# A change to a kernel

A Trainium2 kernel in raw Bass. Each change is traced through the code before it is run; then its result is given, and at the end why.

## The inputs

From the reference program:

~~~python
D_MODEL = 2048
BATCH = 1
SEQ = 256
DEPTH = 1
PLE_DIM = 256
MIX_WIDTH = D_MODEL
LRU_WIDTH = MIX_WIDTH // 2
LRU_BLOCKS = 16
LRU_BLOCK_DIM = LRU_WIDTH // LRU_BLOCKS
CONV_WIDTH = 4
LRU_C = 8.0
HEAD_DIM = 64
N_HEADS = (MIX_WIDTH - LRU_WIDTH) // HEAD_DIM
N_KV = 4
HEADS_PER_KV = N_HEADS // N_KV
KV_W = N_KV * HEAD_DIM
CMP_LEN = 32
CMP_STRIDE = 16
CMP_HIDDEN = 256
SEL_BLOCK = 64
N_SELECT = 16
N_LOCAL_FORCED = 2
WINDOW = 512
Q_BLOCK = 128
SEL_Q_CHUNK = 32
N_BUCKETS = 32
MAX_DISTANCE = 128
D_FF = 4 * D_MODEL
NORM_EPS = 1e-6
NEG_INF = -1e30
FORCE_SCORE = 1e4
IN_SIZES = (LRU_WIDTH, LRU_WIDTH, N_HEADS * HEAD_DIM, KV_W, KV_W, KV_W, KV_W, KV_W, KV_W, 3 * N_HEADS)
IN_DIM = sum(IN_SIZES)
SPLIT_POINTS = tuple(int(v) for v in np.cumsum(IN_SIZES)[:-1])
DEPTH_2 = 2
N_EVEN = (DEPTH_2 + 1) // 2
N_ODD = DEPTH_2 // 2
SB_HEADS = 8
SB_HEAD_DIM = 128
SB_WIDTH = SB_HEADS * SB_HEAD_DIM
SB_BLOCK = 128
GLA_HEADS = 8
GLA_DK = 64
GLA_DV = 128
GLA_GATE_RANK = 16
def setup_inputs(seed=0):
    out = dict(first_inputs(seed))
    for name, value in second_inputs(seed + 1).items():
        if name != "x":
            out[name + "_2"] = value
    return out
def setup_inputs(seed=0):
    import zlib
    import numpy as np
    out = dict(_drawn_inputs(seed))
    spreads = {}
    factors = {'lru_ba': 8.0,
     'lru_bx': 8.0,
     'cmp_pe_k': 4.219,
     'b_gate_2': 2.683,
     'gla_norm_gain_2': 8.0,
     's5_lambda_re_2': 8.0,
     's5_b_re_2': 2.994,
     's5_b_im_2': 3.067,
     's5_c_re_2': 2.982,
     's5_c_im_2': 3.005}
    for name, (base, spread) in spreads.items():
        noise = np.random.default_rng([zlib.crc32(name.encode()), seed]).standard_normal(out[name].shape)
        drawn = base * np.exp(spread * noise) if base else spread * noise
        out[name] = __import__('jax').numpy.asarray(drawn.astype(out[name].dtype))
    for name, factor in factors.items():
        out[name] = (out[name] * factor).astype(out[name].dtype)
    return out
~~~

## The kernel

This version passes the check below. Parts that the changes do not touch are left out, as marked.

~~~python
import numpy as np
import math
from contextlib import ExitStack
import concourse.bass as bass
from concourse import mybir
F32 = mybir.dt.float32
FR = mybir.dt.float32r
ALU = mybir.AluOpType
ACT = mybir.ActivationFunctionType
AX = mybir.AxisListType
P = 128
T = 256
D = 2048
DT = D // P
HALF = 8
EPS = 1e-6
KB = 1024
LT = 8
NH, NG, HD = 16, 4, 64
# ... lines 20 to 42 left out
    at, table = 0, {}
# ... lines 44 to 56 left out
def build(nc, plan, x_t, stream, columns, p_t, lru_w, onehot, rel_bias, toeplitz, sb_mask, gla_masks,
          gate_up, s5_b, s5_c, out):
    PH, NPAIRS = phases(plan)
    sems = {}
    ctx = ExitStack()
    def sem(name):
        if name not in sems:
            sems[name] = ctx.enter_context(nc.semaphore(name))
        return sems[name]
    BASE = 16640
    def at(name, kib, shape, dtype=F32):
        return nc.alloc_sbuf_tensor_at(name, shape, dtype, offset=BASE + int(kib * KB))
    res = at("res", 0, [P, DT, T])
    act = at("act", 16, [P, DT, 2 * T], FR)
    w_raw = at("w_raw", 48, [P, 4, HALF * P])
    w_hi = at("w_hi", 64, [P, 4, HALF * P], FR)
    w_lo = at("w_lo", 80, [P, 4, HALF * P], FR)
    low = at("low", 96, [P, 2, T])
    ev = at("ev", 98, [P, 2, T])
    fv = at("fv", 100, [P, 2, T])
    sg = at("sg", 102, [P, 2, T])
    rms = at("rms", 104, [P, T])
    ssum = at("ssum", 105, [P, T])
    rstd = at("rstd", 106, [P, T])
    cols = at("cols", 107, [P, NCOL])
# ... lines 82 to 87 stand in the diff
    neg_upper = at("neg_upper", 112.25, [P, P])
    A = 112.75
    z = at("z", A, [P, 50, T])
    lru_x = at("lru_x", A + 38, [P, LT, T])
# ... lines 92 to 110 left out
    lru_n = at("lru_n", A + 78, [P, LT, T])
    pt_cmp = at("pt_cmp", A + 46, [NCMP, 2, 2, T])
    stat = at("stat", A + 50, [P, 256])
    bias = at("bias", 16, [P, NH, 384])
# ... lines 115 to 122 stand in the diff
    zs = at("zs", A + 62, [P, 2, 2, 384])
    se = at("se", A + 68, [P, 2, 2, 384])
    sp = at("sp", A + 74, [P, 2, 384])
    sw = at("sw", A + 77, [P, 2, 384])
# ... lines 127 to 165 left out
    def col(name, n=None):
        a, b = COL[name]
        return cols[:, a:b] if n is None else cols[:, a + n:a + n + 1]
    def gain2(layer, which):
        return lambda k: col("norms2", 64 * layer + 16 * which + k)
    bank = [ctx.enter_context(nc.psum_tensor(f"bank{w}", [P, 512], F32)) for w in range(2)]
# ... lines 172 to 188 left out
    NORM = {n: k for k, n in enumerate(order)}
    acts = [n for n in ["in1", "out1", "mlp", "gate", "in2", "out2", "ffn0", "glu", "ffn1"]
            if n in ("mlp", "ffn0", "ffn1") and n in plan
            or n in ("in1", "out1") and "mix1" in plan or n == "gate" and "ple" in plan
            or n in ("in2", "out2") and "mix2" in plan or n == "glu" and "s5" in plan]
    ACTS = {n: k for k, n in enumerate(acts)}
    adds = [n for n in ["post1", "post_mlp", "gate", "post2", "post_ffn0", "post_s5", "post_ffn1"]
            if n in NORM or n == "gate" and "ple" in plan]
    ADDS = {n: DT * (k + 1) for k, n in enumerate(adds)}
    before = {"in1": 0, "mlp": ADDS.get("post1", 0), "gate": ADDS.get("post_mlp", 0),
              "in2": ADDS.get("gate", 0), "ffn0": ADDS.get("post2", 0), "s5": ADDS.get("post_ffn0", 0),
# ... lines 200 to 206 stand in the diff
    SQUARED, n_ = {}, 0
    for name_ in order:
        if not name_.startswith("post"):
            SQUARED[name_] = n_
            n_ += 8 if name_ in ("lru", "nsa") else DT
    YSQ = {name_: k * (2 * (DT - 1) + 1) for k, name_ in enumerate(POSTS)}
    GROUPS, f_no, y_no = [], 0, 0
    for s, sizes, tag in (("mlp", (16,) * FF1_GROUPS, "1_"), ("ffn0", FF2_GROUPS, "2_0_"),
# ... lines 215 to 220 left out
    F_UP2 = min(f0 for (s, g, n, up, down, f0, y0) in GROUPS if s != "mlp")
    half_loaded = [sem(f"half_loaded{q}") for q in range(4)]
    hi_ready, lo_ready = sem("hi_ready"), sem("lo_ready")
    halves_used, low_copied, drained = sem("halves_used"), sem("low_copied"), sem("drained")
    act_hi, act_ready = sem("act_hi"), sem("act_ready")
    squared, y_squares, sum_spread = sem("squared"), sem("y_squares"), sem("sum_spread")
    root_taken, rstd_ready, scaled = sem("root_taken"), sem("rstd_ready"), sem("scaled")
    res_added = sem("res_added")
# ... lines 229 to 235 stand in the diff
    PRIME = 2
    NCONST = 16 * (5 if "mix1" in plan else 2)
    def x_piece(k):
        return sem(f"x_loaded{k // 4}"), 16
    def stream_ready(name):
        return lambda k: (res_added, before[name] - DT + k + 1) if before[name] else x_piece(k)
    def split_pair(i, step, evacuate, last=False):
# ... lines 243 to 250 left out
    def run_phase(eng, name, step, evacuate, unroll=False, behind=None, alone=False, skip=0, tail=None):
        a, b = PH[name]
        a += skip
        end = b == NPAIRS
        if behind:
            looped = LT if a == 0 else 0
            if looped:
                split_pair(0, step, evacuate)
                with eng.Fori(1, looped) as i:
                    split_pair(i, step, evacuate)
            def with_more(i, w):
                (tail if tail and i == b - 1 else evacuate)(i, w)
                behind(2 * (i - a) + w)
            for i in range(a + looped, b):
                split_pair(i, step, with_more, alone and i == b - 1)
            return
        if unroll:
            for i in range(a, b):
                split_pair(i, step, evacuate, i == NPAIRS - 1)
            return
        if a == 0:
            split_pair(0, step, evacuate)
            a = 1
        with eng.Fori(a, b - 1 if end or tail else b) as i:
            split_pair(i, step, evacuate)
        if end or tail:
            split_pair(b - 1, step, tail or evacuate, end)
# ... lines 278 to 287 left out
    def _(sp_eng):
# ... lines 289 to 292 left out
        g0 = PH["glu"][0]
# ... lines 294 to 311 left out
    def _(s):
# ... lines 313 to 321 left out
        def hi(i, q):
            s.wait_ge(half_loaded[q], 16 * (i + 1))
            if not (isinstance(i, int) and i == 0):
                s.wait_ge(halves_used, 4 * i + (q - 3))
            a(w_hi[:, q, :], w_raw[:, q, :], ACT.Copy).then_inc(hi_ready, 1)
        def copy_low(i, w, n=T, src=bank):
            s.wait_ge(halves_used, 4 * i + (2 * w + 2))
            a(low[:, w, 0:n], src[w][:, n:2 * n], ACT.Copy).then_inc(low_copied, 1)
# ... lines 330 to 332 left out
        def norm(name, src, kt, sq_t, width, ready):
            n = NORM[name]
            for k in range(kt if ready else 0):
                s.wait_ge(*ready(k))
                a(sq_t[:, k, :], src[:, k, :], ACT.Square).then_inc(squared, 1)
            s.wait_ge(sum_spread, n + 1)
            a(rms[:, :], m[5][:, 0:T], ACT.Sqrt, bias=eps_col[:, :], scale=1.0 / width).then_inc(root_taken, 1)
        def root(name):
            s.wait_ge(sum_spread, NORM[name] + 1)
            a(rms[:, :], m[5][:, 0:T], ACT.Sqrt, bias=eps_col[:, :], scale=1.0 / D).then_inc(root_taken, 1)
        def root_table():
            a(no_use[:, :], eps_col[:, :], ACT.Sqrt)
# ... lines 345 to 356 left out
        def act_high(name, src, ready):
            for k in range(DT):
                s.wait_ge(*ready(k))
                a(act[:, k, 0:T], src[:, k, :], ACT.Copy).then_inc(act_hi, 1)
        def scaled_ready(name, first=0):
            return lambda k: (scaled, SCALED[name] + k + 1)
# ... lines 363 to 366 left out
        if "mix1" in plan:
# ... lines 368 to 409 left out
            for lo_c, hi_c, off in ((128, 384, 127), (0, 128, 255)):
                src = bass.AP(toeplitz.tensor, off, [[383, P], [384 * P, NH], [1, hi_c - lo_c]])
# ... lines 412 to 462 left out
            for k in range(8):
                s.wait_ge(scaled, SCALED["lru"] + k + 1)
                a(act[:, k, 0:T], lru_n[:, k, :], ACT.Copy).then_inc(act_hi, 1)
            norm("nsa", z[:, 8:16, :], 8, z[:, 24:32, :], LT * P, lambda k: (sem("o_cp"), 8))
            for k in range(8):
                s.wait_ge(scaled, SCALED["nsa"] + k + 1)
                a(act[:, 8 + k, 0:T], z[:, 24 + k, :], ACT.Copy).then_inc(act_hi, 1)
            run_phase(s, "out1", hi, copy_low, tail=low_tail)
        def up1_low(i, w, src=bank):
            copy_low(i, w, src=src)
            s.wait_ge(f_val, 2 * (i - cur[1]) + (w + cur[2] + 1))
            a(fv[:, w, :], fv[:, w, :], ACT.Square).then_inc(sem("f_square"), 1)
            s.wait_ge(sem("f_square"), 2 * (i - cur[1]) + (w + cur[2] + 1))
            a(ffn[:, 2 * (i - cur[1]) + w, 0:T], fv[:, w, :], ACT.Copy).then_inc(f_hi, 1)
        def up2_low(i, w, src=bank):
            copy_low(i, w, src=src)
            if w == 0:
                s.wait_ge(sem("gate_scaled"), (i - cur[1]) + (cur[2] - F_UP2 + 1))
                a(sg[:, 0, :], ev[:, 0, :], ACT.Silu).then_inc(gate_ready, 1)
            else:
                s.wait_ge(f_val, (i - cur[1]) + (cur[2] + 1))
                a(ffn[:, i - cur[1], 0:T], fv[:, 0, :], ACT.Copy).then_inc(f_hi, 1)
        def feed_forward(layer, name, up_low, post, gain):
# ... lines 486 to 491 stand in the diff
                        for w in range(2):
                            up_low(PH[up][0], w, m)
                    run_phase(s, up, hi, up_low, behind=s5_behind if five else None, skip=1 if g == 0 else 0)
                    if g == LAST_GROUP[layer]:
                        root_table()
                    run_phase(s, down, hi, copy_low, behind=s5_behind_down if five else None, alone=five,
                              tail=low_tail if g == LAST_GROUP[layer] else None)
                    if five:
                        s.wait_ge(lo_ready, 4 * PH["glu"][0])
                        s.dma_start(c_raw[:, :, :, :], s5_c).then_inc(sem("c_loaded"), 16)
        cur = [0, 0, 0]
        def s5_behind(u):
            if u == 0:
                if "ffn0" in plan:
                    s.wait_ge(halves_used, 4 * PH["up2_0_2"][0])
                s.dma_start(b_raw[:, :, :, :], s5_b).then_inc(sem("s5_loaded"), 16)
                a(s5t[:, 0, :], col("log_step"), ACT.Exp).then_inc(sem("s5_par"), 1)
# ... lines 509 to 517 left out
        def b_turned(n, dst):
            s.wait_ge(sem("blhs_mm"), n + 1)
            a(dst[:, (n // 4) % 2, 4 * (n % 4):4 * (n % 4) + 4, :], m[n % 4][:, :].rearrange("p (k c) -> p k c", k=4),
              ACT.Copy).then_inc(sem("blhs_cp"), 1)
        def s5_behind_down(u):
            n = u - 8
            if 0 <= n < 8:
# ... lines 525 to 560 stand in the diff
                s.wait_ge(sem("sbv_mm"), n + 1)
                a(sb_v[:, n // 2, 512 * (n % 2):512 * (n % 2) + 512], m[n][:, :], ACT.Copy).then_inc(sem("sbv_cp"), 1)
            def sb_exp(n):
                s.wait_ge(sem("sb_z"), n + 1)
# ... lines 565 to 574 left out
            for n in range(SBH // 2):
# ... lines 576 to 581 left out
                for j in range(2):
                    s.wait_ge(sem("sb_o"), 2 * n + j + 1)
                    a(z[:, 2 * n + j, :], m[4 + j][:, 0:T], ACT.Copy).then_inc(sem("sb_cp"), 1)
# ... lines 585 to 622 left out
        if "s5" in plan:
            norm("s5", res, DT, u5_sq, D, stream_ready("s5"))
            g0 = PH["glu"][0]
# ... lines 626 to 645 left out
            def gelu(b, n):
# ... lines 647 to 649 left out
                for i in range(4):
                    for even in range(2):
                        q0 = 64 * (i % 2) + 32 * even
                        src = (five_a, five_c)[b][2 * n + i // 2][q0:q0 + 32, 0:(k1 - k0) * width].rearrange("p (k c) -> p k c", c=width)
                        if even:
                            first, end, src = 128 * b, 128 * b + 128, src[:, :, 0:64]
                        else:
                            first, end, src = (127, 256, src) if b else (1, 126, src[:, :, 1:64])
# ... lines 658 to 697 left out
    GATES, n_ = {}, 0
    for name_ in PH:
        GATES[name_] = n_
# ... lines 701 to 705 left out
    def _(v):
# ... lines 707 to 712 left out
        def lo(i, q):
            v.wait_ge(hi_ready, 4 * i + (q + 1))
            e.tensor_tensor(w_lo[:, q, :], w_raw[:, q, :], w_hi[:, q, :].bitcast(F32), ALU.subtract).then_inc(lo_ready, 1)
        def drain(i, w, dst, n=T, src=bank):
            v.wait_ge(low_copied, 2 * i + (w + 1))
# ... lines 718 to 724 stand in the diff
            v.wait_ge(rstd_ready, n + 1)
            def scale(k):
                e.scalar_tensor_tensor(y[:, k, :], y[:, k, :], gain(k), rstd[:, :], ALU.mult, ALU.mult).then_inc(y_scaled, 1)
            scale(0)
            for k in range(DT):
                if k + 1 < DT:
                    scale(k + 1)
                v.wait_ge(y_scaled, base + k + 1)
# ... lines 733 to 738 stand in the diff
        def enter_stage(post, post_gain, pre, gain):
            first = PH[FIRST[pre]][0]
            lo(first, 3)
            def low_part(k):
                v.wait_ge(act_hi, DT * ACTS[pre] + k + 1)
                e.scalar_tensor_tensor(act[:, k, T:2 * T], res[:, k, :], gain(k), act[:, k, 0:T].bitcast(F32),
                                       ALU.mult, ALU.subtract).then_inc(act_ready, 1)
# ... lines 746 to 748 left out
            v.wait_ge(root_taken, NORM[pre] + 1)
            e.reciprocal(rms[:, :], rms[:, :]).then_inc(rstd_ready, 1)
            lo(first + 1, 2)
            v.wait_ge(rstd_ready, NORM[pre] + 1)
        def norm(name, src, kt, gain, dst):
            n = NORM[name]
            v.wait_ge(root_taken, n + 1)
            e.reciprocal(rstd[:, :], rms[:, :]).then_inc(rstd_ready, 1)
            v.wait_ge(rstd_ready, n + 1)
            for k in range(kt):
                e.scalar_tensor_tensor(dst[:, k, :], src[:, k, :], gain(k), rstd[:, :],
                                       ALU.mult, ALU.mult).then_inc(scaled, 1)
# ... lines 761 to 765 left out
        def store(name, dst, first=0):
            def evacuate(i, w):
                drain(i, w, dst[:, 2 * (i - PH[name][0]) + w, :])
            return evacuate
        def drain_last(i, dst, add=None):
# ... lines 771 to 912 left out
        def up1(i, w, src=bank):
            drain(i, w, ev[:, w, :], src=src)
            v.wait_ge(drained, 2 * i + (w + 1))
            v.wait_ge(f_ready, 2 * (i - cur[1]) + (w + cur[2] + 1))
            e.scalar_tensor_tensor(fv[:, w, :], ev[:, w, :], 0.0, rms[:, :], ALU.max, ALU.mult).then_inc(f_val, 1)
        def up2(i, w, src=bank):
            drain(i, w, ev[:, w, :], src=src)
            v.wait_ge(drained, 2 * i + (w + 1))
            e.tensor_tensor(ev[:, w, :], ev[:, w, :], rms[:, :], ALU.mult).then_inc(sem(("gate_scaled", "up_scaled")[w]), 1)
            if w == 1:
                v.wait_ge(sem("up_scaled"), (i - cur[1]) + (cur[2] - F_UP2 + 1))
                v.wait_ge(gate_ready, (i - cur[1]) + (cur[4] + 1))
                v.wait_ge(f_ready, (i - cur[1]) + (cur[2] + PRIME))
                e.tensor_tensor(fv[:, 0, :], sg[:, 0, :], ev[:, 1, :], ALU.mult).then_inc(f_val, 1)
        def down_more(i, w):
            v.wait_ge(y_acc, 2 * (i - cur[1]) + (w + cur[3] + 1))
            drain(i, w, ev[:, w, :])
        cur = [0, 0, 0, 0, 0]
        def down_tail(i, w):
# ... lines 932 to 934 left out
            v.wait_ge(y_acc, cur[3] + PRIME)
            drain_last(i, y[:, DT - 1, :], y[:, DT - 1, :])
            square_last()
        cur = [0, 0, 0, 0, 0]
        def feed_forward(layer, name, up_fn, post, post_gain, gain):
            enter_stage(post, post_gain, name, gain)
# ... lines 941 to 946 stand in the diff
                        for w in range(2):
                            up_fn(PH[up][0], w, m)
                    run_phase(v, up, lo, up_fn, behind=s5_behind if five else None, skip=1 if g == 0 else 0)
                    cur[1] = PH[down][0]
                    run_phase(v, down, lo, down_more if g else store(down, y), behind=s5_behind_down if five else None,
                              alone=five, tail=down_tail if g == LAST_GROUP[layer] else None)
        def s5_behind(u):
# ... lines 954 to 957 left out
            if u == 0:
                v.wait_ge(sem("s5_par"), 1)
                e.tensor_tensor(t5(1), t5(0), col("lam_re"), ALU.mult).then_inc(sem("s5_ang"), 1)
# ... lines 961 to 1017 left out
        def bands(q, stage):
            r = q % 2
            dst, c_re, c_im = ((bl_dia, 13, 14), (b_dia, 16, 18))[q // 2]
            for h_ in range(2):
# ... lines 1022 to 1031 left out
                else:
                    v.wait_ge(sem("b_first"), 2 * q + h_ + 1)
                    v.wait_ge(sem("b_second"), 2 * q + h_ + 1)
                    e.tensor_tensor(band, band, b_tmp[pr, :, :], ALU.add if r else ALU.subtract).then_inc(sem("b_done"), 1)
            if stage == 2:
# ... lines 1037 to 1065 stand in the diff
                    v.wait_ge(sem("sb_ex"), 2 * n - 2)
                for j in range(2):
                    v.wait_ge(sem("sb_s"), 2 * n + j + 1)
                    e.scalar_tensor_tensor(zs[:, b, j, :], m[j][:, 0:384], 128 ** -0.5, mask_sb[:, :], ALU.mult, ALU.add).then_inc(sem("sb_zs"), 1)
# ... lines 1070 to 1073 left out
            for k in range(4):
                e.tensor_scalar(gl[:, k, :], bank[k // 2][:, T * (k % 2):T * (k % 2) + T], col("b_gate", k), None, ALU.add).then_inc(sem("gla_gl"), 1)
# ... lines 1076 to 1138 left out
        if "s5" in plan:
# ... lines 1140 to 1207 left out
            def glu(i, w):
                drain(i, w, ev[:, w, :])
                if w == 1:
                    v.wait_ge(drained, 2 * i + 2)
                    v.wait_ge(gate_ready, (i - PH["glu"][0]) + (GATES["glu"] + 1))
                    e.tensor_tensor(y[:, i - PH["glu"][0], :], sg[:, 0, :], ev[:, 1, :], ALU.mult).then_inc(sem("glu_y"), 1)
            def glu_tail(i, w):
                if w == 0:
                    glu(i, w)
                else:
                    drain_last(i, ev[:, 1, :])
                    v.wait_ge(gate_ready, GATES["glu"] + DT)
                    e.tensor_tensor(y[:, DT - 1, :], sg[:, 0, :], ev[:, 1, :], ALU.mult).then_inc(sem("glu_y"), 1)
# ... lines 1221 to 1227 left out
    def _(g):
        e = nc.gpsimd
        e.memset(ones[:, :], 1.0).then_inc(setup, 1)
        e.memset(neg_ones[:, :], -1.0).then_inc(setup, 1)
        e.memset(eps_col[:, :], EPS).then_inc(setup, 1)
        e.memset(ident[:, :], 0.0).then_inc(sem("ident0"), 1)
        g.wait_ge(sem("ident0"), 1)
        e.affine_select(out=ident[:, :], in_=ident[:, :], compare_op=ALU.not_equal, fill=1.0, base=0,
# ... lines 1236 to 1242 stand in the diff
                e.tensor_tensor(act[:, k, T:2 * T], src(k), act[:, k, 0:T].bitcast(F32), ALU.subtract).then_inc(act_ready, 1)
        def s5_zero():
            g.wait_ge(act_ready, DT * (ACTS["ffn0"] + 1))
            e.memset(bl_dia[:, :, :, :], 0.0).then_inc(sem("b_zero"), 1)
        def square_sum(name, begin, ready):
            g.wait_ge(sum_spread, NORM[name])
            e.memset(ssum[:, :], 0.0).then_inc(y_squares, 1)
            for k in range(DT - 1):
# ... lines 1251 to 1253 left out
                e.tensor_tensor(sq[:, k, :], y[:, k, :], y[:, k, :], ALU.mult).then_inc(y_squares, 1)
                g.wait_ge(y_squares, YSQ[name] + 2 * k + 2)
                e.tensor_tensor(ssum[:, :], ssum[:, :], sq[:, k, :], ALU.add).then_inc(y_squares, 1)
        for k in range(0, DT, 4):
            g.wait_ge(*x_piece(k))
        if "mix1" in plan:
# ... lines 1260 to 1263 left out
            square_sum("post1", lambda i, w: None, lambda i, w: (drained, 2 * i + (2 * PH["out1"][0] + w + 1)))
        def feed_forward(layer, name, paired):
            for (s_, gr, n, up, down, f0, y0) in GROUPS:
                if s_ != layer:
                    continue
                def f_low(tile, w):
                    g.wait_ge(f_hi, f0 + 1 + tile)
                    e.tensor_tensor(ffn[:, tile, T:2 * T], fv[:, w, :], ffn[:, tile, 0:T].bitcast(F32), ALU.subtract).then_inc(f_ready, 1)
# ... lines 1272 to 1280 left out
                def accumulate(i, w):
                    g.wait_ge(drained, 2 * i + (2 * PH[down][0] + w + 1))
                    e.tensor_tensor(y[:, 2 * i + w, :], y[:, 2 * i + w, :], ev[:, w, :], ALU.add).then_inc(y_acc, 1)
                if name == "ffn0" and gr == 2:
                    g.wait_ge(halves_used, 4 * PH[down][0])
                    e.memset(b_dia[:, :, :, :], 0.0).then_inc(sem("b_zero"), 1)
                if gr == LAST_GROUP[layer]:
                    square_sum("post_" + name, accumulate, lambda i, w: (y_acc, 2 * i + (PRIME + y0 + w + 1)))
                elif gr:
                    with g.Fori(0, DT // 2) as i:
                        for w in range(2):
                            accumulate(i, w)
# ... lines 1293 to 1308 stand in the diff
                size = 2 << l
                if l >= 2:
                    g.wait_ge(sem("lv_exp"), l - 1)
                cv = cum[:, :, :].rearrange("p k t -> p (k t)").rearrange("p (n b) -> p n b", b=size)
                e.tensor_tensor((dif, dif1)[l % 2][:, :].rearrange("p (n b) -> p n b", b=size), cv,
                                cv[:, :, size // 2 - 1:size // 2].to_broadcast([P, 1024 // size, size]), ALU.subtract).then_inc(sem("lv_sub"), 1)
            act_low("out2", lambda k: z[:, k, :], range(8))
            g.wait_ge(sem("lv_done"), 2 * LEVELS)
            g.wait_ge(sem("gn_si"), 1)
            def gate(k):
                g.wait_ge(sem("gn_o"), k + 1)
                e.tensor_tensor(z[:, 8 + k, :], z[:, 8 + k, :], z[:, 40 + k, :], ALU.mult).then_inc(sem("gn_y"), 1)
# ... lines 1321 to 1333 left out
            square_sum("post2", lambda i, w: None, lambda i, w: (drained, 2 * i + (2 * PH["out2"][0] + w + 1)))
# ... lines 1335 to 1347 left out
    def _(pe):
        mm = nc.tensor.matmul
        def unit(i, w, x, kt, n=T, tile_ready=None, two_back=False):
            if two_back:
                pe.wait_ge(drained, 2 * (i - 1) + (w - 1))
            elif not (isinstance(i, int) and i == 0):
                pe.wait_ge(drained, 2 * i + (w - 1))
            hk = kt // 2
            for h in range(2):
                q = 2 * w + h
                pe.wait_ge(lo_ready, 4 * i + (q + 1))
                for k in range(hk):
                    wt = slice(k * P, (k + 1) * P)
                    if tile_ready:
                        pe.wait_ge(*tile_ready(h * hk + k))
                    mm(bank[w][:, 0:2 * n], w_hi[:, q, wt], x(h * hk + k, 0, 2 * n), start=(h == 0 and k == 0), stop=False)
                for k in range(hk):
                    wt = slice(k * P, (k + 1) * P)
# ... lines 1366 to 1373 stand in the diff
                if k == DT - 1:
                    last.then_inc(sum_spread, 1)
            for h in range(2):
                pe.wait_ge(lo_ready, 4 * i + 3 + h)
                for k8 in range(HALF):
                    k = HALF * h + k8
                    wt = slice(k8 * P, k8 * P + P)
                    pe.wait_ge(act_ready, DT * ACTS[pre] + k + 1)
                    for w in range(2):
                        mm(m[w][:, :], w_hi[:, 2 * w + h, wt], act[:, k, :], start=(k == 0), stop=False)
                    for w in range(2):
# ... lines 1385 to 1397 stand in the diff
                    for w in range(2):
                        unit(i, w, x, kt)
                return
            unit(start, 0, x, kt, tile_ready=tile_ready)
            if behind and start:
                behind(0)
            unit(start, 1, x, kt)
            if behind and start:
                behind(1)
            looped = end if not behind else LT if start == 0 else start + 1
            if looped > start + 1:
                with pe.Fori(start + 1, looped) as i:
                    for w in range(2):
                        unit(i, w, x, kt)
            for i in range(looped, end):
                for w in range(2):
                    unit(i, w, x, kt)
                    behind(2 * (i - start) + w)
        x_act = lambda k, a_, b_: act[:, k, a_:b_]
# ... lines 1417 to 1434 left out
        def norm(name, squares=None, kt=DT):
            if squares is None:
                pe.wait_ge(y_squares, YSQ[name] + 2 * (DT - 1) + 1)
                mm(m[5][:, 0:T], ones[:, :], ssum[:, :], start=True, stop=False)
                pe.wait_ge(last_square, POSTS.index(name) + 1)
                mm(m[5][:, 0:T], ones[:, :], sq[:, DT - 1, :], start=False, stop=True).then_inc(sum_spread, 1)
                return
            for k in range(kt):
                pe.wait_ge(squared, SQUARED[name] + k + 1)
                last = mm(m[5][:, 0:T], ones[:, :], squares[:, k, :], start=(k == 0), stop=(k == kt - 1))
            last.then_inc(sum_spread, 1)
        def act_tile(name):
            return lambda k: (act_ready, DT * ACTS[name] + k + 1)
        pe.wait_ge(setup, 5)
        pe.wait_ge(consts, NCONST)
        if "mix1" in plan:
# ... lines 1451 to 1546 left out
            pe.wait_ge(root_taken, NORM["lru"] + 1)
# ... lines 1548 to 1557 left out
            norm("nsa", z[:, 24:32, :], 8)
            gemm("out1", x_act, 16, act_tile("out1"))
            norm("post1")
        def feed_forward(layer, name):
            for (s_, g_, n, up, down, f0, y0) in GROUPS:
                if s_ != layer:
                    continue
# ... lines 1565 to 1596 stand in the diff
                                               z[:, 16 + 4 * (n % 2) + k, 128 * (n // 2):128 * (n // 2) + 128], ident[:, :])
                last.then_inc(sem("sbv_mm"), 1)
            pe.wait_ge(sem("mix2_loaded"), 32)
            for k in range(4):
                last = mm(bank[k // 2][:, T * (k % 2):T * (k % 2) + T], w_gu[:, 128 * k:128 * k + 128], z[0:16, 48, :], start=True, stop=True)
            last.then_inc(sem("gl_mm"), 1)
            pe.wait_ge(sem("sbv_cp"), 4)
            def sb_scores(n):
                for j in range(2):
# ... lines 1606 to 1609 left out
                    mm(m[j][:, T:384], z[:, 8 + h, 128:T], z[:, h, 128:T], start=True, stop=True).then_inc(sem("sb_s"), 1)
            sb_scores(0)
            for n in range(SBH // 2):
# ... lines 1613 to 1615 left out
                for j in range(2):
# ... lines 1617 to 1620 left out
                    mm(m[2 + j][:, T:384], neg_upper[:, :], sp[:, j, T:384], start=True, stop=True).then_inc(sem("sb_u"), 1)
# ... lines 1622 to 1630 left out
            def gla_scores(it):
# ... lines 1632 to 1647 left out
                for n in range(2 if r == 2 else 4):
                    o = m[2 + it % 2][:, 128 * n:128 * n + 128]
                    if r == 0 and n < 2:
                        src = z[:, 32 + h, 128 * n:128 * n + 128]
                    else:
                        src = v_first[:, it % 2, n, :]
                    last = nc.tensor.transpose(o, src, ident[:, :])
                last.then_inc(sem("gv_mm"), 1)
            def gla_results(it):
# ... lines 1657 to 1662 left out
                for n in range(2 if r == 2 else 4):
                    if r == 0 and n < 2:
                        dst = o[:, 128 * n:128 * n + 128]
                    else:
                        dst = tokens(o[:, 0:T], 2 << (4 * r + n - 2), True)
# ... lines 1668 to 1684 left out
        if "s5" in plan:
# ... lines 1686 to 1695 left out
            def inputs(b):
                for rnd in range(4):
                    dst = (five_a, five_b)[rnd % 2]
# ... lines 1699 to 1716 left out
            def outputs(b):
# ... lines 1718 to 1724 left out
                for kt in range(DT):
# ... lines 1726 to 1731 left out
                    dst, per = (five_c, 7) if b else (five_a, 8)
# ... lines 1733 to 1766 left out
def weight_stream(plan, w):
# ... lines 1768 to 1770 left out
        at = table[name][0] * 4
# ... lines 1772 to 1790 left out
    if "ple" in plan:
        pj = tiles(w["proj"])
        put("proj", pj.reshape(2, 8, P, 2, P).transpose(0, 2, 1, 3, 4).reshape(2, P, 16, P))
        put("gate", tiles(w["gate"]))
# ... lines 1795 to 1822 left out
def kernel(plan=PLAN, **inputs):
# ... lines 1824 to 1863 left out
    lru = np.stack([a["lru_wa"][0], a["lru_wx"][0]]).reshape(2, LT, 2, HD, HD).transpose(2, 3, 0, 1, 4).reshape(P, 2, LT, HD)
# ... lines 1865 to 1880 left out
    args["toeplitz"] = nc.dram_tensor("toeplitz", (NH, P, 384), F32, kind="Internal").ap()
    out = nc.dram_tensor("out", (D, T), F32, kind="ExternalOutput").ap()
    build(nc, plan, out=out, **args)
    r = run(nc, [arrays], core_ids=[0])
    return np.ascontiguousarray(r.results[0]["out"].T)[None]
~~~

## The check

Each version is built for the chip and then run in the instruction-level simulator with its race detector on. The run must end, and the outputs must be finite and agree with the reference within bounds. A version can fail by a data race, a semaphore race, a deadlock, NaN or inf, wrong values, a read of memory that it has not written, or a refusal by the build. The simulator fills memory that was never written with NaN and refuses most reads of bytes that still belong to an earlier tile.

## Change 1, to the kernel above

~~~diff
--- before.py
+++ after.py
@@ -82,6 +82,7 @@
     eps_col = at("eps_col", 110.5625, [P, 1])
     lru_c = at("lru_c", 110.59375, [P, LT])
     no_use = at("no_use", 110.65625, [P, 1])
+    counted = at("counted", 110.6875, [P, 2])
     ident = at("ident", 110.75, [P, P])
     ones = at("ones", 111.25, [P, P])
     neg_ones = at("neg_ones", 111.75, [P, P])
@@ -115,8 +116,10 @@
     ffn = at("ffn", A, [P, DT, 2 * T], FR)
     y = at("y", A + 38, [P, DT, T])
     sq = at("sq", A + 54, [P, DT, T])
-    p_in = at("p_in", A + 70, [P, 2, T])
-    p_s = at("p_s", A + 72, [P, 2, 2 * T], FR)
+    pj = at("pj", A, [P, DT, T])
+    act_g = at("act_g", A + 54, [P, DT, 2 * T], FR)
+    p_s = at("p_s", A + 86, [P, 2, 2 * T], FR)
+    p_in = at("p_in", A + 90, [P, 2, T])
     mask_sb = at("mask_sb", A + 50, [P, 384])
     w_gu = at("w_gu", A + 52, [16, 512])
     sb_v = at("sb_v", A + 54, [P, 2, 1024])
@@ -200,7 +203,7 @@
               "ffn1": ADDS.get("post_s5", 0)}
     SCALED, n_ = {}, 0
     for name_ in order:
-        if name_ in ("in1", "lru", "nsa", "in2", "s5"):
+        if name_ in ("in1", "lru", "nsa", "s5"):
             SCALED[name_] = n_
             n_ += 8 if name_ in ("lru", "nsa") else DT
     POSTS = [n for n in order if n.startswith("post")]
@@ -229,7 +232,7 @@
     f_val, f_hi, f_ready, y_acc = sem("f_val"), sem("f_hi"), sem("f_ready"), sem("y_acc")
     gate_ready = sem("gate_ready")
     y_scaled, last_square = sem("y_scaled"), sem("last_square")
-    FIRST = {"mlp": "up1_0", "ffn0": "up2_0_0", "ffn1": "up2_1_0"}
+    FIRST = {"gate": "gate", "mlp": "up1_0", "ffn0": "up2_0_0", "ffn1": "up2_1_0"}
     LAST_GROUP = {"mlp": FF1_GROUPS - 1, "ffn0": len(FF2_GROUPS) - 1, "ffn1": len(FF2_GROUPS) - 1}
     scan_step = [sem(f"scan_step{h}") for h in range(2)]
     consts, setup = sem("consts"), sem("setup")
@@ -486,6 +489,11 @@
             enter_stage(post, name, gain)
             for (s_, g, n, up, down, f0, y0) in GROUPS:
                 if s_ == layer:
+                    if layer == "mlp" and g == 0:
+                        s.dma_start(p_in[:, :, :], p_t.rearrange("(k p) t -> p k t", p=P)).then_inc(sem("p_loaded"), 16)
+                    if layer == "mlp" and g == 1:
+                        s.wait_ge(sem("p_loaded"), 16)
+                        a(p_s[:, :, 0:T], p_in[:, :, :], ACT.Copy).then_inc(sem("p_hi"), 1)
                     cur[:] = [n, PH[up][0], f0]
                     five = s_ == "ffn0" and g == 2
                     if g == 0:
@@ -525,36 +533,62 @@
                 b_turned(8 + n, b_lhs)
         if "mlp" in plan:
             feed_forward("mlp", "mlp", up1_low, "post1", lambda k: col("norm_mlp_pre", k))
-            root("post_mlp")
         if "ple" in plan:
-            s.dma_start(p_in[:, :, :], p_t.rearrange("(k p) t -> p k t", p=P)).then_inc(sem("p_loaded"), 16)
-            s.wait_ge(sem("p_loaded"), 16)
-            a(p_s[:, :, 0:T], p_in[:, :, :], ACT.Copy).then_inc(sem("p_hi"), 1)
-            act_high("gate", res, stream_ready("gate"))
-            i0 = PH["proj"][0]
+            i0, g0 = PH["proj"][0], PH["gate"][0]
             hi(i0, 3)
-            for mt in range(DT):
+            def keep_proj(mt):
                 if mt % 4 == 3:
                     s.wait_ge(halves_used, 4 * i0 + mt // 4 + 1)
                 else:
                     s.wait_ge(sem("proj_mm"), mt + 1 - mt // 4)
-                a(low[:, mt % 2, :], bank[mt % 2][:, T:2 * T], ACT.Copy).then_inc(low_copied if mt % 8 == 7 else sem("proj_low"), 1)
+                a(pj[:, mt, :], m[2 + mt % 3][:, 0:T], ACT.Copy).then_inc(sem("proj_cp"), 1)
+                if mt % 4 == 3:
+                    hi(g0, mt // 4)
+            keep_proj(0)
+            keep_proj(1)
+            root("post_mlp")
+            for k in range(DT):
+                if k + 2 < DT:
+                    keep_proj(k + 2)
+                s.wait_ge(res_added, before["gate"] - DT + k + 1)
+                a(act_g[:, k, 0:T], res[:, k, :], ACT.Copy).then_inc(act_hi, 1)
             for q in range(3):
-                hi(i0 + 1, q)
-            def gate_low(i, w):
-                copy_low(i, w)
+                hi(g0 + 1, q)
+            def gate_low(i, w, src=bank):
+                copy_low(i, w, src=src)
                 s.wait_ge(drained, 2 * i + (w + 1))
-                s.wait_ge(sem("ple_used"), 2 * (i - PH["gate"][0]) + (w + 1))
+                u = 2 * (i - g0) + w
+                if u >= 2:
+                    s.wait_ge(sem("ple_gated"), u - 1)
                 a(sg[:, w, :], ev[:, w, :], ACT.Sigmoid).then_inc(gate_ready, 1)
-            run_phase(s, "gate", hi, gate_low)
+            def next_high(k):
+                s.wait_ge(res_added, before["in2"] - DT + k + 1)
+                a(act[:, k, 0:T], res[:, k, :], ACT.Copy, scale=gain2(0, 0)(k)).then_inc(act_hi, 1)
+                a(y[:, k, :], res[:, k, :], ACT.Square).then_inc(squared, 1)
+            def gate_behind(u):
+                if u >= 2:
+                    next_high(u - 2)
+            for w in range(2):
+                gate_low(g0, w, m)
+                gate_behind(w)
+            run_phase(s, "gate", hi, gate_low, behind=lambda u: gate_behind(u + 2), skip=1)
+            root_table()
+            next_high(DT - 2)
+            next_high(DT - 1)
         if "mix2" in plan:
             s.wait_ge(res_added, before["in2"]) if before["in2"] else None
             s.dma_start(mask_sb[:, :], sb_mask[:, 0:384]).then_inc(sem("mix2_loaded"), 16)
             s.dma_start(w_gu[:, :], gate_up).then_inc(sem("mix2_loaded"), 16)
-            norm("in2", res, DT, sq, D, stream_ready("in2"))
-            act_high("in2", sq, scaled_ready("in2"))
-            run_phase(s, "in2", hi, copy_low)
-            s.wait_ge(drained, 2 * PH["in2"][1])
+            a2 = PH["in2"][0]
+            hi(a2, 3)
+            hi(a2 + 1, 0)
+            root("in2")
+            copy_low(a2, 0)
+            hi(a2 + 1, 1)
+            hi(a2 + 1, 2)
+            copy_low(a2, 1)
+            run_phase(s, "in2", hi, copy_low, skip=1)
+            s.wait_ge(sem("z_ready"), 50)
             s.dma_start(masks[:, :, :], gla_masks).then_inc(sem("masks_loaded"), 16)
             a(z[:, 40:48, :], z[:, 40:48, :], ACT.Silu).then_inc(sem("gn_si"), 1)
             for n in range(4):
@@ -718,7 +752,7 @@
             e.tensor_tensor(dst, src[w][:, 0:n], low[:, w, 0:n], ALU.add).then_inc(drained, 1)
         def square_last():
             e.tensor_tensor(sq[:, DT - 1, :], y[:, DT - 1, :], y[:, DT - 1, :], ALU.mult).then_inc(last_square, 1)
-        def add_residual(post, gain, low_part=None):
+        def add_residual(post, gain, low_part=None, between=None):
             n, base = NORM[post], DT * POSTS.index(post)
             v.wait_ge(root_taken, n + 1)
             e.reciprocal(rstd[:, :], rms[:, :]).then_inc(rstd_ready, 1)
@@ -733,6 +767,8 @@
                 e.tensor_tensor(res[:, k, :], res[:, k, :], y[:, k, :], ALU.add).then_inc(res_added, 1)
                 if low_part and k >= 2:
                     low_part(k - 2)
+                if between:
+                    between(k)
             if low_part:
                 low_part(DT - 2)
                 low_part(DT - 1)
@@ -941,6 +977,9 @@
             for (s_, g, n, up, down, f0, y0) in GROUPS:
                 if s_ == layer:
                     v.wait_ge(y_acc, PRIME + y0)
+                    if layer == "mlp" and g == 1:
+                        v.wait_ge(sem("p_hi"), 1)
+                        e.tensor_tensor(p_s[:, :, T:2 * T], p_in[:, :, :], p_s[:, :, 0:T].bitcast(F32), ALU.subtract).then_inc(sem("p_ready"), 1)
                     cur[:] = [n, PH[up][0], f0, y0, GATES[up]]
                     five = s_ == "ffn0" and g == 2
                     if g == 0:
@@ -1037,29 +1076,60 @@
                 v.wait_ge(sem("b_done"), 2 * q + 2)
         if "mlp" in plan:
             feed_forward("mlp", "mlp", up1, "post1", lambda k: col("norm_mix_post", k), lambda k: col("norm_mlp_pre", k))
-            add_residual("post_mlp", lambda k: col("norm_mlp_post", k))
         if "ple" in plan:
-            v.wait_ge(sem("p_hi"), 1)
-            e.tensor_tensor(p_s[:, :, T:2 * T], p_in[:, :, :], p_s[:, :, 0:T].bitcast(F32), ALU.subtract).then_inc(sem("p_ready"), 1)
-            i0 = PH["proj"][0]
+            i0, g0 = PH["proj"][0], PH["gate"][0]
             lo(i0, 3)
-            for mt in range(DT):
-                if mt % 8 == 7:
-                    v.wait_ge(low_copied, 2 * i0 + mt // 8 + 1)
-                else:
-                    v.wait_ge(sem("proj_low"), mt + 1 - mt // 8)
-                e.tensor_tensor(y[:, mt, :], bank[mt % 2][:, 0:T], low[:, mt % 2, :],
-                                ALU.add).then_inc(drained if mt % 8 == 7 else sem("proj_y"), 1)
+            def gate_part(k):
+                v.wait_ge(act_hi, DT * ACTS["gate"] + k + 1)
+                e.tensor_tensor(act_g[:, k, T:2 * T], res[:, k, :], act_g[:, k, 0:T].bitcast(F32), ALU.subtract).then_inc(act_ready, 1)
+            def gate_weights(k):
+                if k in (3, 6, 9, 12):
+                    lo(g0, k // 3 - 1)
+            add_residual("post_mlp", lambda k: col("norm_mlp_post", k), gate_part, gate_weights)
             for q in range(3):
-                lo(i0 + 1, q)
-            def gate(i, w):
+                lo(g0 + 1, q)
+            def gate(i, w, src=bank):
+                drain(i, w, ev[:, w, :], src=src)
+            def next_low(k):
+                v.wait_ge(act_hi, DT * ACTS["in2"] + k + 1)
+                e.scalar_tensor_tensor(act[:, k, T:2 * T], res[:, k, :], gain2(0, 0)(k), act[:, k, 0:T].bitcast(F32),
+                                       ALU.mult, ALU.subtract).then_inc(act_ready, 1)
+            def add_gated(u):
+                v.wait_ge(gate_ready, GATES["gate"] + u + 1)
+                v.wait_ge(sem("proj_cp"), DT)
+                e.tensor_tensor(pj[:, u, :], pj[:, u, :], sg[:, u % 2, :], ALU.mult).then_inc(sem("ple_gated"), 1)
+                v.wait_ge(sem("ple_gated"), u + 1)
+                e.tensor_tensor(res[:, u, :], res[:, u, :], pj[:, u, :], ALU.add).then_inc(res_added, 1)
+            def gate_behind(u):
+                if u >= 1:
+                    add_gated(u - 1)
+                if u >= 3:
+                    next_low(u - 3)
+            for w in range(2):
+                gate(g0, w, m)
+                gate_behind(w)
+            run_phase(v, "gate", lo, gate, behind=lambda u: gate_behind(u + 2), skip=1)
+            add_gated(DT - 1)
+            for k in range(DT - 3, DT):
+                next_low(k)
+        if "mix2" in plan:
+            def scaled_z(i, w):
                 drain(i, w, ev[:, w, :])
-            run_phase(v, "gate", lo, gate)
-        if "mix2" in plan:
-            norm("in2", res, DT, gain2(0, 0), sq)
-            run_phase(v, "in2", lo, store("in2", z))
+                v.wait_ge(drained, 2 * i + (w + 1))
+                e.tensor_tensor(z[:, 2 * (i - PH["in2"][0]) + w, :], ev[:, w, :], rms[:, :], ALU.mult).then_inc(sem("z_ready"), 1)
+            a2 = PH["in2"][0]
+            lo(a2, 3)
+            lo(a2 + 1, 0)
+            v.wait_ge(root_taken, NORM["in2"] + 1)
+            e.reciprocal(rms[:, :], rms[:, :]).then_inc(rstd_ready, 1)
+            v.wait_ge(rstd_ready, NORM["in2"] + 1)
+            scaled_z(a2, 0)
+            lo(a2 + 1, 1)
+            lo(a2 + 1, 2)
+            scaled_z(a2, 1)
+            run_phase(v, "in2", lo, scaled_z, skip=1)
             v.wait_ge(sem("mix2_loaded"), 32)
-            v.wait_ge(drained, 2 * PH["in2"][1])
+            v.wait_ge(sem("z_ready"), 50)
             def sb_logits(n):
                 b = n % 2
                 if n >= 2:
@@ -1236,7 +1306,6 @@
                         pattern=[[-1, P]], channel_multiplier=1).then_inc(setup, 1)
         e.memset(fv[:, 0, 0:2], 0.0).then_inc(f_ready, PRIME)
         e.memset(fv[:, 0, 2:4], 0.0).then_inc(y_acc, PRIME)
-        e.memset(fv[:, 0, 4:6], 0.0).then_inc(sem("ple_used"), PRIME)
         def act_low(name, src, tiles_=range(DT)):
             for k in tiles_:
                 g.wait_ge(act_hi, DT * ACTS[name] + k + 1)
@@ -1293,16 +1362,17 @@
         if "mlp" in plan:
             feed_forward("mlp", "mlp", False)
         if "ple" in plan:
-            act_low("gate", lambda k: res[:, k, :])
-            with g.Fori(0, DT // 2) as i:
-                for w in range(2):
-                    g.wait_ge(gate_ready, 2 * i + (GATES["gate"] + w + 1))
-                    e.tensor_tensor(y[:, 2 * i + w, :], y[:, 2 * i + w, :], sg[:, w, :], ALU.mult).then_inc(sem("ple_used"), 1)
-                    g.wait_ge(sem("ple_used"), 2 * i + (PRIME + w + 1))
-                    e.tensor_tensor(res[:, 2 * i + w, :], res[:, 2 * i + w, :], y[:, 2 * i + w, :], ALU.add).then_inc(res_added, 1)
+            g.wait_ge(sem("proj_cp"), DT)
+            e.memset(counted[:, 0:1], 0.0).then_inc(low_copied, 2)
+            e.memset(counted[:, 1:2], 0.0).then_inc(drained, 2)
+            g.wait_ge(sum_spread, NORM["post_mlp"] + 1)
+            e.memset(ssum[:, :], 0.0).then_inc(sem("in2_sum"), 1)
+            for k in range(DT - 1):
+                g.wait_ge(squared, SQUARED["in2"] + k + 1)
+                g.wait_ge(sem("in2_sum"), k + 1)
+                e.tensor_tensor(ssum[:, :], ssum[:, :], y[:, k, :], ALU.add).then_inc(sem("in2_sum"), 1)
         if "mix2" in plan:
-            act_low("in2", lambda k: sq[:, k, :])
-            g.wait_ge(drained, 2 * PH["in2"][1])
+            g.wait_ge(sem("z_ready"), 50)
             e.memset(one_row[:, :], 1.0).then_inc(sem("one_row"), 1)
             g.wait_ge(sem("gla_cum"), 4)
             for l in range(LEVELS):
@@ -1366,8 +1436,8 @@
                     last = mm(bank[w][:, n:2 * n], w_lo[:, q, wt], x(h * hk + k, 0, n), start=False,
                               stop=(h == 1 and k == hk - 1))
                 last.then_inc(halves_used, 1)
-        def first_pair(pre):
-            i, n = PH[FIRST[pre]][0], NORM[pre]
+        def first_pair(pre, act=act, squares=True):
+            i = PH[FIRST[pre]][0]
             def add_square(k):
                 pe.wait_ge(squared, SQUARED[pre] + k + 1)
                 last = mm(m[5][:, 0:T], ones[:, :], y[:, k, :], start=(k == 0), stop=(k == DT - 1))
@@ -1385,13 +1455,25 @@
                         last = mm(m[w][:, T:2 * T], w_lo[:, 2 * w + h, wt], act[:, k, 0:T], start=False, stop=(k == DT - 1))
                     if k8 == HALF - 1:
                         last.then_inc(halves_used, 1 + 2 * h)
-                    if k:
+                    if k and squares:
                         add_square(k - 1)
-            add_square(DT - 1)
-        def gemm(name, x, kt, tile_ready, behind=None, entered=None):
+            if squares:
+                add_square(DT - 1)
+        def gemm(name, x, kt, tile_ready, behind=None, entered=None, after_first=None):
             start, end = PH[name]
+            if after_first:
+                unit(start, 0, x, kt, tile_ready=tile_ready)
+                after_first()
+                unit(start, 1, x, kt)
+                with pe.Fori(start + 1, end) as i:
+                    for w in range(2):
+                        unit(i, w, x, kt)
+                return
             if entered:
-                first_pair(entered)
+                if entered == "gate":
+                    first_pair(entered, act_g, False)
+                else:
+                    first_pair(entered)
                 for w in range(2):
                     unit(start + 1, w, x, kt, two_back=True)
                 with pe.Fori(start + 2, end) as i:
@@ -1565,32 +1647,36 @@
                 five = s_ == "ffn0" and g_ == 2
                 gemm(up, x_act, 16, act_tile(name), behind=s5_behind if five else None, entered=name if g_ == 0 else None)
                 gemm(down, x_ffn, n, lambda k: (f_ready, PRIME + f0 + k + 1), behind=s5_behind_down if five else None)
-            norm("post_" + name)
+            if name != "mlp":
+                norm("post_" + name)
         if "mlp" in plan:
             feed_forward("mlp", "mlp")
         if "ple" in plan:
             pe.wait_ge(sem("p_ready"), 1)
             i0 = PH["proj"][0]
-            if i0:
-                pe.wait_ge(drained, 2 * i0)
             for mt in range(DT):
                 q = mt // 4
+                if mt == 2:
+                    norm("post_mlp")
                 pe.wait_ge(lo_ready, 4 * i0 + q + 1)
-                if mt >= 2:
-                    if (mt - 2) % 8 == 7:
-                        pe.wait_ge(drained, 2 * i0 + 1)
-                    else:
-                        pe.wait_ge(sem("proj_y"), mt - 1 - (mt >= 9))
+                if mt >= 3:
+                    pe.wait_ge(sem("proj_cp"), mt - 2)
+                dst = m[2 + mt % 3][:, 0:T]
                 for k in range(2):
                     wt = slice((2 * (mt % 4) + k) * P, (2 * (mt % 4) + k + 1) * P)
-                    mm(bank[mt % 2][:, :], w_hi[:, q, wt], p_s[:, k, :], start=(k == 0), stop=False)
-                    last = mm(bank[mt % 2][:, T:2 * T], w_lo[:, q, wt], p_s[:, k, 0:T], start=False, stop=(k == 1))
+                    mm(dst, w_hi[:, q, wt], p_s[:, k, 0:T], start=(k == 0), stop=False)
+                    mm(dst, w_hi[:, q, wt], p_s[:, k, T:2 * T], start=False, stop=False)
+                    last = mm(dst, w_lo[:, q, wt], p_s[:, k, 0:T], start=False, stop=(k == 1))
                 last.then_inc(halves_used if mt % 4 == 3 else sem("proj_mm"), 1)
-            gemm("gate", x_act, 16, act_tile("gate"))
+            gemm("gate", lambda k, a_, b_: act_g[:, k, a_:b_], 16, act_tile("gate"), entered="gate")
         if "mix2" in plan:
-            norm("in2", sq)
-            gemm("in2", x_act, 16, act_tile("in2"))
-            pe.wait_ge(drained, 2 * PH["in2"][1])
+            def in2_norm():
+                pe.wait_ge(sem("in2_sum"), DT)
+                mm(m[5][:, 0:T], ones[:, :], ssum[:, :], start=True, stop=False)
+                pe.wait_ge(squared, SQUARED["in2"] + DT)
+                mm(m[5][:, 0:T], ones[:, :], y[:, DT - 1, :], start=False, stop=True).then_inc(sum_spread, 1)
+            gemm("in2", x_act, 16, act_tile("in2"), after_first=in2_norm)
+            pe.wait_ge(sem("z_ready"), 50)
             for n in range(4):
                 for k in range(4):
                     last = nc.tensor.transpose(m[n][:, 128 * k:128 * k + 128],
~~~

### Trace

1. The hunks in diff order.
- Adds `counted` at 110.6875, `[P, 2]`.
- Adds `pj` at A and `act_g` at A+54, and moves `p_s` to A+86 and `p_in` to A+90.
- Removes "in2" from `SCALED`; adds "gate" to `FIRST`.
- Scalar: loads `p_in` in mlp group 0 and makes `p_s` high in group 1. The projection goes through m[2..4] into `pj`. The gate stage reads `act_g`; `next_high` writes `act` and squares into `y`. in2 is entered with `root("in2")`.
- Vector: makes `p_s` low, adds the `between` callback, `gate_part`, `add_gated` and `next_low`, and evacuates through `scaled_z` with `z_ready`.
- Pool: drops `ple_used`, adds +2 on `low_copied` and +2 on `drained`, and sums `y` into `ssum` under `in2_sum`.
- PE: `first_pair` takes an operand and may skip squares. Projection banks, `after_first` and `in2_norm` are new.

2. `counted` takes 8 bytes from 110.6875, just past `no_use`, whose 4 bytes start at 110.65625. `ident` starts at 110.75, so nothing overlaps. The highest new end is `p_in` at A+92 = 204.75 KiB, plus the 16.25 KiB base: 16640 + 209664 = 226304 bytes, against 224 KiB = 229376. It fits.

3. Does `pj` (A..A+16) overwrite `ffn` while it is read? `keep_proj(0)` waits for `proj_mm` 1, and that matmul follows the last down matmuls on PE, where matmuls complete in program order. Closed. `act_g` covers `sq`: its first write follows `root("post_mlp")`, which waits on the `sum_spread` posted after PE read `sq[:, DT - 1, :]`. Closed as well. Users of A+86..A+92 during mix1 are partly left out.

4. Projection banks: mt=3 reuses m[2] and waits `proj_cp` 1; mt=15 waits 13, which is copy 12 of the same bank. The norm at mt=2 uses m[5]. Scalar performs copies 0 and 1 before its root, and PE reaches the norm without needing any copy. No cycle there.

5. Weights for the gate: `hi(g0, 0)` follows `keep_proj(3)` in scalar trip k=1, while vector asks for `lo(g0, 0)` at k=3. The last is `hi(g0, 3)` after `keep_proj(15)` in trip 13, which needs residual tiles up to 12 already added. Vector asks at k=12, after adding tile 12. `between(k)` stands after the add, so this does not deadlock.

6. Pool's +2: let B = 2*i0 be the count before the projection. Vector's first gate drain waits `low_copied` B+3, which is Pool's 2 plus scalar's 1. Scalar's second increment comes only after `drained` B+3, so that wait needs both contributors. Scalar's `drained` B+3 likewise needs Pool's 2 and vector's first. PE's two-back wait for B+1 is different: either Pool's +2 or vector's first +1 can meet it, and Pool's `drained` increment is not ordered with vector's. The data in `bank[0]` is still safe, since its last user finished before `post_mlp` was formed. This remains a weaker semaphore suspicion.

7. The gate loop: for u=2 scalar waits `ple_gated` 1, so `sg[:, 0, :]` is free. `next_high(0)` waits for the first gated residual, which vector adds in `gate_behind(1)`. At u=15, scalar performs `next_high(13)` and vector adds tile 14. After the phase, `add_gated(15)` releases `next_high(15)`. The counts agree.

8. `next_high` ends with `a(y[:, k, :], res[:, k, :], ACT.Square).then_inc(squared, 1)`. So `y` holds the in2 squares and must live until they are summed. Pool reads tiles 0..14 with `e.tensor_tensor(ssum[:, :], ssum[:, :], y[:, k, :], ALU.add)`. PE reads tile 15 in `in2_norm` with `mm(m[5][:, 0:T], ones[:, :], y[:, DT - 1, :], start=False, stop=True)`.

9. What else lies on those bytes? `y` is 16 tiles of 1 KiB from A+38, ending at A+54. Tile 12 is A+50..A+51, tile 13 is A+51..A+52, tile 14 is A+52..A+53 and tile 15 is A+53..A+54. `mask_sb` is `[P, 384]` at A+50: 1.5 KiB over tile 12 and half of tile 13. `w_gu` is `[16, 512]` at A+52: 2 KiB over tiles 14 and 15 on partitions 0 to 15.

10. When are those two written? Directly after `next_high(DT - 1)`, scalar executes `s.wait_ge(res_added, before["in2"])`, then both `s.dma_start` calls. That count is posted by vector's `add_gated(15)`, before tile 15 is even squared. The wait says nothing about the last counts of `squared`, `in2_sum` or `sum_spread`. `root("in2")`, which does wait for the sum, comes after both DMAs.

11. Could a wait inside the preceding commands cover the DMA? `next_high(14)` and `next_high(15)` wait only on `res_added`. Pool's read of `y[:, 14, :]` waits `squared` for tile 14 and posts `in2_sum` 16, which only PE awaits. PE's read of tile 15 comes after `unit(start, 0, ...)` of in2, well after scalar has issued the DMAs. Neither reader is awaited by scalar before the DMAs. The Square writes to tiles 14 and 15 also have no completion wait before `w_gu` is loaded over them. Per the Trainium skill's DMA page, a DMA is issued once the issuing sequencer's semaphore waits pass, and the SDMA engines themselves wait on nothing; so only semaphore waits, or for the ACT writes an explicit drain, could order it behind the ACT writes and the Pool and PE reads.

12. The old code put in2 squares in `sq` at A+54, clear of `mask_sb` and `w_gu`. There `y` was dead once `res_added` was complete, so the old wait sufficed. The change moved the squares to `y` and left that wait as it was.

13. Remaining: `z` ends at A+50 and is written only after `rstd_ready` of in2, so its overlap with `y` tiles 0..11 is ordered by `sum_spread`. `scaled_z` over `pj` is on vector itself, after `add_gated(15)` and behind vector's waits for in2's `root_taken` and `rstd_ready`. `z_ready` 50 equals 25 pairs of two.

14. Ranking: the `mask_sb` and `w_gu` DMAs over live squares in `y` are unordered on every schedule, against PE's read of tile 15 in particular. The race detector should name that first. On a chip, mask or gate weights could enter the sum of squares, or squares could corrupt `w_gu`. The two-source wait on `drained` is only a possible semaphore complaint. The forecast is a data race.

Verdict before the run: it fails with a data race (chance of passing: 4 in 100).

### Result

The version failed with a semaphore race.

~~~text
SemaphoreRace: DVE (I-5072) increments semaphore 108:drained from 188 to 189 and is not ordered after PE (I-13464)'s wait for it >= 187, which can be met by Pool (I-9114) (incremented it to 188) and also by this update: on hardware the wait may pass after either.
~~~

## Trying a fix

Step 6 found it: PE's 187 is B+1 with B = 186, Pool's +2 gives 188, DVE's first gate drain 189. Pool must post `drained` before releasing `low_copied`, which DVE awaits. Steps 8 to 12's separate DMA race is mended too: both loads move behind `root("in2")`.

~~~diff
--- before.py
+++ after.py
@@ -578,10 +578,10 @@
         if "mix2" in plan:
             s.wait_ge(res_added, before["in2"]) if before["in2"] else None
-            s.dma_start(mask_sb[:, :], sb_mask[:, 0:384]).then_inc(sem("mix2_loaded"), 16)
-            s.dma_start(w_gu[:, :], gate_up).then_inc(sem("mix2_loaded"), 16)
             a2 = PH["in2"][0]
             hi(a2, 3)
             hi(a2 + 1, 0)
             root("in2")
+            s.dma_start(mask_sb[:, :], sb_mask[:, 0:384]).then_inc(sem("mix2_loaded"), 16)
+            s.dma_start(w_gu[:, :], gate_up).then_inc(sem("mix2_loaded"), 16)
             copy_low(a2, 0)
             hi(a2 + 1, 1)
@@ -1364,6 +1364,7 @@
         if "ple" in plan:
             g.wait_ge(sem("proj_cp"), DT)
+            e.memset(counted[:, 1:2], 0.0).then_inc(drained, 2)
+            g.wait_ge(drained, 2 * PH["gate"][0])
             e.memset(counted[:, 0:1], 0.0).then_inc(low_copied, 2)
-            e.memset(counted[:, 1:2], 0.0).then_inc(drained, 2)
             g.wait_ge(sum_spread, NORM["post_mlp"] + 1)
             e.memset(ssum[:, :], 0.0).then_inc(sem("in2_sum"), 1)
~~~

DVE's first gate drain needs `low_copied` 189, so Pool's late +2 places it after Pool's wait for `drained` 188. PE's wait can then count only Pool's increment, and DVE's is ordered behind it. Pool's new wait is met by its own increment, so no cycle arises. `root("in2")` waits for both readers of the squares before the loads start. The remaining risk is a fault in left-out lines, such as users of the moved `p_in` and `p_s`. Chance of passing: 77 in 100.

The patched version passed the check.

The run confirms that the patched version passes; it was not run on a chip. Posting `drained` before `low_copied` on Pool cures the ambiguity by adding an order that was missing. Moving the loads gives up their overlap with the start of in2. No run tested that hunk alone, so its need rests on the code. Vector could instead wait for `drained` 188 before its first gate drain; that was not run.

## Why change 1 failed

The message states the rule: a wait that one engine's increment meets must not also be reachable by another engine's unordered increment. An increment the wait did not count but could be met by instead is safe only behind the wait or behind those it counted. Before the change the projection's `drained` counts came from vector alone, in its queue's order.

On a chip this pair likely harms nothing (not run). `bank[0]` was last read before `post_mlp`'s sum, which PE had already formed; the first gate pair uses `m`. PE's next wait, for 188, cannot pass without Pool's 2, and the waits above 188 need both contributions.

The trace in hindsight. Step 6 found the exact pair, then called it "a weaker semaphore suspicion" because the bank's data was safe. That assumed the checker needs damaged data; an ambiguous wait is a failure by itself.

Step 14 went wrong in ranking. It said the detector should name the DMAs first, but scalar issues those after its whole gate phase, while PE's two-back wait comes at the second gate pair. Program order showed which is likely met first.

The finding of steps 8 to 12 stands on the code, though no run shows it. In the patched version both DMAs follow `root("in2")`, whose `sum_spread` wait comes after PE's reads of `ssum` and of `y[:, DT - 1, :]`.

To carry over. When a change pads a shared counter from another engine, list every wait that can pass before all the increments are in. Each increment that the wait did not count but could be met by instead must be ordered after the wait or after the increments it counted; one ordered after neither is a failure in the check even if the data is safe. Rank several faults by where they stand in the program.
